# A change to a kernel

A Trainium2 kernel in Tile. Each change is traced through the code before it is run; then its result is given, and at the end why.

## The inputs

From the reference program:

~~~python
D_MODEL = 1024
BATCH = 1
SEQ = 512
DEPTH = 2
N_Q_HEADS = 8
N_KV_HEADS = 2
HEAD_DIM = 64
Q_GROUP = N_Q_HEADS // N_KV_HEADS
WINDOW = 128
BLOCK = 128
ROPE_THETA = 500000.0
ROT_DIM = HEAD_DIM // 4
ATTN_WIDTH = N_Q_HEADS * HEAD_DIM
KV_WIDTH = N_KV_HEADS * HEAD_DIM
NEG_INF = -1e30
CONV_WIDTH = D_MODEL // 2
CONV_K = 3
SSM_WIDTH = D_MODEL // 2
SSM_GROUP = 16
SSM_GROUPS = SSM_WIDTH // SSM_GROUP
SSM_STATE = 64
DT_MIN = 1e-3
DT_MAX = 1e-1
N_BRANCH = 3
GATE_WIDTH = N_BRANCH * D_MODEL
FFN_HIDDEN = -(-8 * D_MODEL // (3 * 256)) * 256
NORM_EPS = 1e-6
IN_SIZES = (ATTN_WIDTH, KV_WIDTH, KV_WIDTH, CONV_WIDTH, CONV_WIDTH, CONV_WIDTH, SSM_WIDTH, GATE_WIDTH)
IN_COLS = sum(IN_SIZES)
IN_SPLITS = tuple(int(v) for v in np.cumsum(IN_SIZES)[:-1])
kernel_name = "hybrid_gated_swa_conv_s5_block"
~~~

The reference program's inputs, by name, type and shape:

~~~text
x: float32 [1, 512, 1024]
norm_mix: float32 [2, 1024]
w_in: float32 [2, 1024, 5888]
b_gate: float32 [2, 3072]
attn_sinks: float32 [2, 8]
w_attn_o: float32 [2, 512, 1024]
conv_w: float32 [2, 3, 512]
w_conv_o: float32 [2, 512, 1024]
ssm_a_re: float32 [2, 32, 64]
ssm_a_im: float32 [2, 32, 64]
ssm_b_re: float32 [2, 32, 64, 16]
ssm_b_im: float32 [2, 32, 64, 16]
ssm_c_re: float32 [2, 32, 16, 64]
ssm_c_im: float32 [2, 32, 16, 64]
ssm_d: float32 [2, 512]
ssm_log_dt: float32 [2, 32]
w_ssm_glu: float32 [2, 512, 512]
w_ssm_o: float32 [2, 512, 1024]
w_mix_o: float32 [2, 1024, 1024]
norm_ffn: float32 [2, 1024]
w_ffn_in: float32 [2, 1024, 5632]
w_ffn_out: float32 [2, 2816, 1024]
norm_final: float32 [1024]
~~~

## The kernel

This version passes the check below. Parts that the changes do not touch are left out, as marked.

~~~python
from contextlib import ExitStack
import numpy as np
import concourse.bass as bass
import concourse.tile as tile
from concourse import mybir
from concourse._compat import with_exitstack
F32 = mybir.dt.float32
F32R = mybir.dt.float32r
I32 = mybir.dt.int32
AF = mybir.ActivationFunctionType
ALU = mybir.AluOpType
PSUM = bass.MemoryType.PSUM
P = 128
D = 1024
S = 512
DEPTH = 2
KT = D // P
NH = 8
NKV = 2
HD = 64
NB = S // P
ROT = 16
HALF = ROT // 2
THETA = 500000.0
CW = 512
GRP = 16
NSTATE = 64
TJ = 8
NCK = S // TJ
# ... lines 30 to 35 stand in the diff
V_FIN = DEPTH * V_LEN
V_ALL = V_FIN + 8
@with_exitstack
def hybrid_kernel(ctx, tc, xin, wst, vec, ssp, ssb, cst, out):
    nc = tc.nc
    V, A, T = nc.vector, nc.scalar, nc.tensor
    cp = ctx.enter_context(tc.tile_pool(name="cp", bufs=1))
    wp = ctx.enter_context(tc.tile_pool(name="wp", bufs=3))
    up = ctx.enter_context(tc.tile_pool(name="up", bufs=1))
    ap = ctx.enter_context(tc.tile_pool(name="ap", bufs=1))
# ... lines 46 to 79 stand in the diff
        T.matmul(o, wh, xl, start=False, stop=False)
        T.matmul(o, wl, xh, start=False, stop=stop)
    def gemm(o, w, kcols, xs):
        n = len(xs)
        for k in range(n):
            c = kcols(k)
            mm3(o, (w[0][:, c], w[1][:, c]), xs[k], k == 0, k == n - 1)
    def split(src, scale, shape=(P, S), hi=None, lo=None):
        if hi is None:
            hi, lo = u2(list(shape), F32R, "hi"), u2(list(shape), F32R, "lo")
        if scale is None:
            A.copy(hi, src)
            V.tensor_tensor(out=lo, in0=src, in1=hi.bitcast(F32), op=ALU.subtract)
        else:
            A.activation(hi, src, AF.Copy, scale=scale)
            V.scalar_tensor_tensor(
                out=lo, in0=src, scalar=scale, in1=hi.bitcast(F32), op0=ALU.mult, op1=ALU.subtract
            )
        return hi, lo
    def norm_accumulate(x, k, ssum):
        sq = u2([P, S], F32, "sq")
        A.activation(sq, x, AF.Square)
        if k == 0:
# ... lines 103 to 109 stand in the diff
        ms = small([P, NB], "n_ms")
        V.tensor_scalar(out=ms, in0=pm, scalar1=1.0 / D, scalar2=EPS, op0=ALU.mult, op1=ALU.add)
        hs = small([P, NB], "n_hs")
        V.tensor_scalar(out=hs, in0=ms, scalar1=-0.5, scalar2=None, op0=ALU.mult)
        half = small([P, NB], "n_half", I32)
        V.tensor_scalar(out=half, in0=ms.bitcast(I32), scalar1=1, scalar2=None, op0=ALU.logical_shift_right)
        y0 = small([P, NB], "n_y0", I32)
        V.tensor_scalar(out=y0, in0=half, scalar1=-1.0, scalar2=float(0x5F3759DF), op0=ALU.mult, op1=ALU.add)
        y = y0.bitcast(F32)
        for it in range(4):
            t = small([P, NB], f"n_t{it}")
            V.tensor_tensor(out=t, in0=y, in1=y, op=ALU.mult)
            V.tensor_tensor(out=t, in0=t, in1=hs, op=ALU.mult)
            yn = small([P, NB], f"n_y{it + 1}")
            V.scalar_tensor_tensor(out=yn, in0=t, scalar=1.5, in1=y, op0=ALU.add, op1=ALU.mult)
            y = yn
# ... lines 126 to 131 stand in the diff
        A.copy(rb, pr)
        r2 = None
# ... lines 134 to 167 stand in the diff
        else:
            V.tensor_scalar(out=out, in0=in0, scalar1=s1, scalar2=s2, op0=o0, op1=o1)
        return out
    def tt(out, a, b, op):
        V.tensor_tensor(out=out, in0=a, in1=b, op=op)
        return out
# ... lines 174 to 179 stand in the diff
        ts(k, x, factor, MAGIC, ALU.mult, ALU.add)
        k2 = tmp()
        ts(k2, k, MAGIC, None, ALU.subtract)
        return k2
    def exp_of(x0):
# ... lines 185 to 199 left out
    def sincos_of(y):
        k = round_of(y, 1.0 / (2 * np.pi))
        c1 = 6.28125
        c2 = 0.0019350051879882812
# ... lines 204 to 223 left out
    def double_angle(c, s):
        s2 = stt(tiny(), s, 2.0, c, ALU.mult, ALU.mult)
        t = tt(tmp(), s, s, ALU.mult)
        c2 = ts(tiny(), t, -2.0, 1.0, ALU.mult, ALU.add)
# ... lines 228 to 232 left out
    pw = cp.tile([P, 2, 9, LQ], F32, name="pw")
# ... lines 234 to 237 left out
    for lo_, hi_, by in ((2, 3, 1), (3, 5, 2), (5, 9, 4)):
        n = hi_ - lo_
        dst = [pw[:, i, lo_:hi_] for i in range(2)]
        src = [pw[:, i, lo_ - by : hi_ - by] for i in range(2)]
        m = [pw[:, i, by : by + 1].to_broadcast([P, n, LQ]) for i in range(2)]
        t1 = sp.tile([P, 4, LQ], F32, tag="pw_t1", bufs=1, name="pw_t1")
        t2 = sp.tile([P, 4, LQ], F32, tag="pw_t2", bufs=1, name="pw_t2")
# ... lines 245 to 257 left out
    f_re, f_im = tiny(), tiny()
    t = tt(tmp(), nre, a_re, ALU.mult)
    t2 = tt(tmp(), nim, a_im, ALU.mult)
    t = tt(tmp(), t, t2, ALU.add)
    tt(f_re, t, rden, ALU.mult)
    t = tt(tmp(), nim, a_re, ALU.mult)
# ... lines 264 to 324 stand in the diff
        tt(o_re, t1, t2, ALU.subtract)
        tt(t1, a[0], b[1], ALU.mult)
        tt(t2, a[1], b[0], ALU.mult)
        if neg_im:
# ... lines 329 to 349 stand in the diff
            for q in range(4):
                T.transpose(pv[:, q], xb[i][:, q].rearrange("p j h -> p (j h)"), ident)
# ... lines 352 to 374 stand in the diff
                q, g2 = g // 2, g % 2
                T.matmul(
# ... lines 377 to 405 stand in the diff
            for g2 in range(2):
                T.matmul(py[g2][:, q], mt[:, 2 * q + g2], ut[:, 2 * q + g2], start=True, stop=False)
            for i in range(2):
                for g2 in range(2):
                    rows = slice(g2 * 64, g2 * 64 + 64)
                    T.matmul(
                        py[g2][:, q, 1:NCK], cl[i][rows, q].rearrange("p j h -> p (j h)"),
                        xs[i][rows, q, 0 : NCK - 1], start=False, stop=(i == 1),
# ... lines 414 to 453 stand in the diff
            tt(td, h2, cs, ALU.mult)
# ... lines 455 to 461 stand in the diff
        qt = split(pq, None, shape=(P, 4, P))
        pk = auxps([P, NKV, P], "pkt")
        for j in range(NKV):
            T.transpose(pk[:, j], qkf[1][:, j * P : (j + 1) * P], ident)
        toks = slice(n * P, (n + 1) * P)
        ko = slice((n % 2) * P, (n % 2) * P + P)
# ... lines 468 to 474 stand in the diff
            for hp in range(2):
                for par in range(2):
                    rows = slice(64 * par, 64 * par + 64)
# ... lines 478 to 498 stand in the diff
                s_ = st[h // 2][:, h % 2, keys]
                A.activation(s_, s_, AF.Exp, scale=0.125, bias=nm[:, h : h + 1], accum_out=rs[:, h : h + 1])
            tt(rs, rs, es, ALU.add)
# ... lines 502 to 626 stand in the diff
            px = mmps([P, S], "px")
            gemm(px, w, lambda k: slice(k * P, (k + 1) * P), mg)
            xo = u2([P, S], F32, "xres")
            nc.sync.dma_start(xo, (xin if l == 0 else xspill)[:, m])
            tt(xo, xo, px, ALU.add)
# ... lines 632 to 638 stand in the diff
                [P, KT, S], F32, name="xspill"
            )
        xg, ssum = [], None
        for gi, (f0, f1) in enumerate(FGROUPS):
            hid = []
            for f in range(f0, f1):
# ... lines 645 to 651 stand in the diff
                tt(ub, pu, rb2, ALU.mult)
                stt(ga, th, 1.0, ga, ALU.add, ALU.mult)
                tt(ga, ga, ub, ALU.mult)
# ... lines 655 to 661 stand in the diff
                if gi == len(FGROUPS) - 1:
                    if last_layer:
                        ssum = norm_accumulate(xres[m], m, ssum)
                    else:
# ... lines 666 to 672 stand in the diff
        nc.sync.dma_start(out[:, m], y)
def _perm():
    o = np.arange(4)[:, None, None]
    h = np.arange(GRP)[None, :, None]
    g = np.arange(8)[None, None, :]
    return ((8 * o + g) * GRP + h).reshape(-1)
def _pkc(w, c0, c1):
    k = w.shape[0] // P
    return w[:, c0:c1].reshape(k, P, c1 - c0).transpose(1, 0, 2).reshape(P, -1)
def _weights(i):
    pm = _perm()
    chunks = []
    for l in range(DEPTH):
# ... lines 686 to 691 left out
        for kk in range(2):
            chunks.append(_pkc(w[kk * 512 : (kk + 1) * 512], OFF_K, OFF_K + 256))
        for m in range(4):
            for off in (OFF_CC, OFF_CX, OFF_CB):
                chunks.append(_pkc(w, off + m * P, off + (m + 1) * P))
# ... lines 697 to 709 stand in the diff
        for f0, f1 in FGROUPS:
            for f in range(f0, f1):
                chunks.append(_pkc(fi, f * P, (f + 1) * P))
                chunks.append(_pkc(fi, FFN + f * P, FFN + (f + 1) * P))
            for m in range(KT):
                chunks.append(_pkc(fo[f0 * P : f1 * P], m * P, (m + 1) * P))
    st = np.zeros((len(chunks), P, 1024), np.float32)
# ... lines 717 to 719 left out
def _layout(i):
# ... lines 721 to 724 left out
    vec = np.zeros((P, V_ALL), np.float32)
# ... lines 726 to 734 left out
    a["vec"] = vec
    ssp = np.zeros((P, 3, DEPTH * 16), np.float32)
    for n, name in enumerate(("ssm_a_re", "ssm_a_im")):
        ssp[:, n] = i[name].reshape(DEPTH, 16, 2, NSTATE).transpose(2, 3, 0, 1).reshape(P, -1)
# ... lines 739 to 749 stand in the diff
    own, before = (np.where(ok, 0.0, -8e30).astype(np.float32) for ok in (kj <= q, kj > q))
    mask = np.concatenate([own, before, own], 1)
    inv = (np.float32(THETA) ** (-np.arange(0, ROT, 2, dtype=np.float32) / np.float32(ROT))).astype(np.float32)
# ... lines 753 to 759 stand in the diff
    from concourse.bass_utils import run_bass_kernel_spmd
    arrays = _layout({k: np.asarray(v) for k, v in inputs.items()})
    nc = bacc.Bacc("TRN2", target_bir_lowering=False, num_devices=1)
    args = [
        nc.dram_tensor(n, arrays[n].shape, F32, kind="ExternalInput").ap()
        for n in ("xin", "wst", "vec", "ssp", "ssb", "cst")
# ... lines 766 to 772 stand in the diff
~~~

## The check

Each version is built for the chip and then run in the instruction-level simulator with its race detector on. The run must end, and the outputs must be finite and agree with the reference within bounds. A version can fail by a data race, a semaphore race, a deadlock, NaN or inf, wrong values, a read of memory that it has not written, or a refusal by the build. The simulator fills memory that was never written with NaN and refuses most reads of bytes that still belong to an earlier tile. Tile gives a tile its slot at its first write; tiles of one tag take their slots in the order in which the code first writes them, while other ready work may be reordered; a deadlock over slots is found when the kernel is built.

## Change 1, to the kernel above

~~~diff
--- before.py
+++ after.py
@@ -30,6 +30,8 @@
 FFN = 2816
 NFT = FFN // P
 EPS = 1e-6
+SSM_AT = [(0, 1, 13, 15, 17, 20, 29), (14, 15, 17, 19, 21, 24, 30), (18, 19, 21, 23, 25, 28, 31), (22, 23, 25, 27, 29, 32, 33)]
+ATT_AT, ATT_LAG = (0, 2, 4, 6, 8), 4
 FGROUPS = [(0, 8), (8, 16), (16, 22)]
 OFF_K, OFF_V, OFF_CB, OFF_CC, OFF_CX, OFF_U, OFF_G = 512, 640, 768, 1280, 1792, 2304, 2816
 V_NM, V_NF, V_BG, V_CW, V_SD, V_SK, V_LEN = 0, 8, 16, 40, 52, 56, 64
@@ -46,34 +48,51 @@
     sp = ctx.enter_context(tc.tile_pool(name="sp", bufs=2))
     ps = ctx.enter_context(tc.tile_pool(name="ps", bufs=1, space=PSUM))
     NU2 = 60
+    NWP, NRAW, AHEAD = 3, 2, 2
     def u2(shape, dt=F32, name="u2"):
         return up.tile(shape, dt, tag="u2", bufs=NU2, name=name)
     def mmps(shape, name):
-        return ps.tile(shape, F32, tag="mm", bufs=5, name=name)
+        return ps.tile(shape, F32, tag="mm", bufs=4, name=name)
     def auxps(shape, name):
-        return ps.tile(shape, F32, tag="aux", bufs=3, name=name)
+        return ps.tile(shape, F32, tag="aux", bufs=4, name=name)
     def small(shape, name, dt=F32, bufs=2):
         return sp.tile(shape, dt, tag=name, bufs=bufs, name=name)
     vecs = cp.tile([P, V_ALL], F32, name="vecs")
-    nc.sync.dma_start(vecs, vec)
-    csts = cp.tile([P, 4 * P + NB * ROT], F32, name="csts")
-    nc.sync.dma_start(csts, cst)
+    nc.scalar.dma_start(vecs, vec)
+    csts = cp.tile([P, 4 * P + NB * ROT + GRP], F32, name="csts")
     mask = csts[:, 0 : 3 * P]
     ident = csts[:, 3 * P : 4 * P]
-    rope = csts[:, 4 * P :].rearrange("p (n two e) -> p n two e", n=NB, two=2)
+    rope = csts[:, 4 * P : 4 * P + NB * ROT].rearrange("p (n two e) -> p n two e", n=NB, two=2)
+    same_h = csts[:, 4 * P + NB * ROT :]
     ones = cp.tile([P, P], F32, name="ones")
     nc.gpsimd.memset(ones, 1.0)
-    wnext = [0]
-    def chunk(n=1024):
-        i = wnext[0]
-        wnext[0] += 1
-        raw = wp.tile([P, 1024], F32, tag="raw", bufs=3, name="raw")
-        nc.sync.dma_start(raw[:, :n], wst[i, :, :n])
-        hi = wp.tile([P, 1024], F32R, tag="whi", bufs=3, name="whi")
+    sizes = []
+    for l in range(DEPTH):
+        sizes += [1024] * 22
+        for b in range(3):
+            sizes += [1024] * KT + [S] * 12 if b == 2 else [1024] * 2 + [S, 1024] * 6 + [S] * 2
+        sizes += [1024] * KT
+        for f0, f1 in FGROUPS:
+            sizes += [1024] * (2 * (f1 - f0)) + [(f1 - f0) * P] * KT
+    ready = []
+    loaded = [0]
+    def load_chunk(queue=nc.sync):
+        i = loaded[0]
+        if i == len(sizes):
+            return
+        loaded[0] += 1
+        n = sizes[i]
+        raw = wp.tile([P, 1024], F32, tag="raw", bufs=NRAW, name="raw")
+        queue.dma_start(raw[:, :n], wst[i, :, :n])
+        hi = wp.tile([P, 1024], F32R, tag="whi", bufs=NWP, name="whi")
+        lo = wp.tile([P, 1024], F32R, tag="wlo", bufs=NWP, name="wlo")
         A.copy(hi[:, :n], raw[:, :n])
-        lo = wp.tile([P, 1024], F32R, tag="wlo", bufs=3, name="wlo")
         V.tensor_tensor(out=lo[:, :n], in0=raw[:, :n], in1=hi[:, :n].bitcast(F32), op=ALU.subtract)
-        return hi, lo
+        ready.append((hi, lo))
+    def chunk():
+        while len(ready) <= AHEAD and loaded[0] < len(sizes):
+            load_chunk()
+        return ready.pop(0)
     def mm3(o, w, x, start, stop):
         (wh, wl), (xh, xl) = w, x
         T.matmul(o, wh, xh, start=start, stop=False)
@@ -103,7 +122,7 @@
             return sq
         V.tensor_tensor(out=ssum, in0=ssum, in1=sq, op=ALU.add)
         return ssum
-    def norm_scale(ssum, want_r2):
+    def norm_steps(ssum, want_r2, got):
         pm = auxps([P, NB], "pm")
         for i in range(NB):
             T.matmul(pm[:, i : i + 1], ssum[:, i * P : (i + 1) * P], ones[:, 0:1], start=True, stop=True)
@@ -126,6 +145,7 @@
         dg = u2([P, NB, P], F32, "dg")
         for i in range(NB):
             V.tensor_scalar(out=dg[:, i], in0=ident, scalar1=y[:, i : i + 1], scalar2=None, op0=ALU.mult)
+        yield
         pr = auxps([P, S], "pr")
         T.matmul(pr, ones, dg.rearrange("p n q -> p (n q)"), start=True, stop=True)
         rb = ap.tile([P, S], F32, tag="rb", bufs=2, name="rb")
@@ -134,34 +154,10 @@
         if want_r2:
             r2 = ap.tile([P, S], F32, tag="r2", bufs=1, name="r2")
             V.tensor_tensor(out=r2, in0=rb, in1=rb, op=ALU.mult)
-        return y, rb, r2
+        got += [y, rb, r2]
+        yield
     def vcol(l, base, i):
         return vecs[:, l * V_LEN + base + i : l * V_LEN + base + i + 1]
-    xg, ssum = [], None
-    xtiles = []
-    for k in range(KT):
-        x = u2([P, S], F32, "x")
-        nc.sync.dma_start(x, xin[:, k])
-        xg.append(split(x, vcol(0, V_NM, k)))
-        ssum = norm_accumulate(x, k, ssum)
-    rcol, rb, r2 = norm_scale(ssum, True)
-    NQ = 16
-    LQ = DEPTH * NQ
-    sspt = cp.tile([P, 3, LQ], F32, name="sspt")
-    nc.sync.dma_start(sspt, ssp)
-    ssbt = cp.tile([P, 4, DEPTH, NQ, GRP], F32, name="ssbt")
-    nc.sync.dma_start(ssbt, ssb)
-    hb = cp.tile([P, DEPTH, 24], F32, name="hb")
-    for l in range(DEPTH):
-        V.tensor_scalar(
-            out=hb[:, l], in0=vecs[:, l * V_LEN + V_BG : l * V_LEN + V_BG + 24], scalar1=0.5, scalar2=None, op0=ALU.mult
-        )
-    _n = [0]
-    def tiny(dt=F32, shape=(P, LQ)):
-        _n[0] += 1
-        return cp.tile(list(shape), dt, name=f"ssm_c{_n[0]}")
-    def tmp(dt=F32, shape=(P, LQ)):
-        return sp.tile(list(shape), dt, tag="ssm_tmp", bufs=8, name="ssm_tmp")
     def ts(out, in0, s1, s2, o0, o1=None):
         if s2 is None:
             V.tensor_scalar(out=out, in0=in0, scalar1=s1, scalar2=None, op0=o0)
@@ -174,6 +170,43 @@
     def stt(out, a, s, b, o0, o1):
         V.scalar_tensor_tensor(out=out, in0=a, scalar=s, in1=b, op0=o0, op1=o1)
         return out
+    KC = lambda k: slice(k * P, (k + 1) * P)
+    load_chunk(nc.scalar)
+    xt = [u2([P, S], F32, "x") for _ in range(KT)]
+    for k in range(KT):
+        nc.sync.dma_start(xt[k], xin[:, k])
+    xg = [split(xt[k], vcol(0, V_NM, k)) for k in range(KT)]
+    nc.sync.dma_start(csts, cst)
+    def u_products(ssum):
+        pus, got = [], []
+        norm = norm_steps(ssum, True, got)
+        for o in range(4):
+            w = chunk()
+            pu = mmps([P, S], "pu")
+            gemm(pu, w, KC, xg)
+            pus.append(pu)
+            if o >= 2:
+                next(norm)
+        return pus, got
+    ssum = None
+    for k in range(KT):
+        ssum = norm_accumulate(xt[k], k, ssum)
+    pus, rs_ = u_products(ssum)
+    NQ = 16
+    LQ = DEPTH * NQ
+    sspt = cp.tile([P, 3, LQ], F32, name="sspt")
+    nc.scalar.dma_start(sspt, ssp)
+    hb = cp.tile([P, DEPTH, 24], F32, name="hb")
+    sink8 = cp.tile([P, DEPTH, NH], F32, name="sink8")
+    for l in range(DEPTH):
+        ts(sink8[:, l], vecs[:, l * V_LEN + V_SK : l * V_LEN + V_SK + NH], 8.0, None, ALU.mult)
+        ts(hb[:, l], vecs[:, l * V_LEN + V_BG : l * V_LEN + V_BG + 24], 0.5, None, ALU.mult)
+    _n = [0]
+    def tiny(dt=F32, shape=(P, LQ)):
+        _n[0] += 1
+        return cp.tile(list(shape), dt, name=f"ssm_c{_n[0]}")
+    def tmp(dt=F32, shape=(P, LQ)):
+        return sp.tile(list(shape), dt, tag="ssm_tmp", bufs=8, name="ssm_tmp")
     MAGIC = 12582912.0
     def round_of(x, factor):
         k = tmp()
@@ -264,61 +297,19 @@
     t2 = tt(tmp(), nre, a_im, ALU.mult)
     t = tt(tmp(), t, t2, ALU.subtract)
     tt(f_im, t, rden, ALU.mult)
-    bb = [cp.tile([P, LQ, GRP], F32, name=f"bb{i}") for i in range(2)]
-    b_in = [ssbt[:, i].rearrange("p l q h -> p (l q) h") for i in range(2)]
-    c_in = [ssbt[:, 2 + i].rearrange("p l q h -> p (l q) h") for i in range(2)]
-    fb = [f.unsqueeze(2).to_broadcast([P, LQ, GRP]) for f in (f_re, f_im)]
-    bt = [u2([P, LQ, GRP], F32, "bt") for _ in range(2)]
-    tt(bt[0], b_in[0], fb[0], ALU.mult)
-    tt(bt[1], b_in[1], fb[1], ALU.mult)
-    tt(bb[0], bt[0], bt[1], ALU.subtract)
-    bt = [u2([P, LQ, GRP], F32, "bt") for _ in range(2)]
-    tt(bt[0], b_in[1], fb[0], ALU.mult)
-    tt(bt[1], b_in[0], fb[1], ALU.mult)
-    tt(bb[1], bt[0], bt[1], ALU.add)
     cph, sph = c1_, s1_
     r8 = er
     for _ in range(3):
         cph, sph = double_angle(cph, sph)
         r8 = tt(tiny(), r8, r8, ALU.mult)
-    bd = [cp.tile([P, 4, P], F32, name=f"bd{i}") for i in range(2)]
-    for b in bd:
-        nc.gpsimd.memset(b, 0.0)
+    bd = [cp.tile([P, 4 * 130], F32, name=f"bd{i}") for i in range(2)]
+    for b_ in bd:
+        nc.gpsimd.memset(b_, 0.0)
     kpad = cp.tile([P, 15 * GRP], F32, name="kpad")
     nc.gpsimd.memset(kpad[:, 0 : 7 * GRP], 0.0)
     vhl = [cp.tile([P, 2, NKV, 3 * HD], F32R, name=f"v{i}") for i in range(2)]
     for v in vhl:
         nc.gpsimd.memset(v.bitcast(F32), 0.0)
-    def ssm_tables(l):
-        tab = [[u2([P, 8, NCK], F32, "tab") for _ in range(2)] for _ in range(2)]
-        for half in range(2):
-            qs = slice(l * NQ + half * 8, l * NQ + half * 8 + 8)
-            tc_, tn_ = tab[half]
-            V.memset(tc_[:, :, 0:1], 1.0)
-            V.memset(tn_[:, :, 0:1], 0.0)
-            c, s = cph[:, qs], sph[:, qs]
-            n = 1
-            while n < NCK:
-                t1 = u2([P, 8, NCK], F32, "tabt")
-                t2 = u2([P, 8, NCK], F32, "tabt")
-                cb = c.unsqueeze(2).to_broadcast([P, 8, n])
-                sb = s.unsqueeze(2).to_broadcast([P, 8, n])
-                tt(t1[:, :, :n], tc_[:, :, :n], cb, ALU.mult)
-                tt(t2[:, :, :n], tn_[:, :, :n], sb, ALU.mult)
-                tt(tc_[:, :, n : 2 * n], t1[:, :, :n], t2[:, :, :n], ALU.subtract)
-                tt(t1[:, :, :n], tc_[:, :, :n], sb, ALU.mult)
-                tt(t2[:, :, :n], tn_[:, :, :n], cb, ALU.mult)
-                tt(tn_[:, :, n : 2 * n], t1[:, :, :n], t2[:, :, :n], ALU.add)
-                n *= 2
-                if n < NCK:
-                    s2 = small([P, 8], f"ph_s{n}", bufs=1)
-                    c2 = small([P, 8], f"ph_c{n}", bufs=1)
-                    stt(s2, s, 2.0, c, ALU.mult, ALU.mult)
-                    t = small([P, 8], "ph_t", bufs=2)
-                    tt(t, s, s, ALU.mult)
-                    ts(c2, t, -2.0, 1.0, ALU.mult, ALU.add)
-                    c, s = c2, s2
-        return tab
     def cplx(o_re, o_im, a, b, t1, t2, neg_im=False):
         tt(t1, a[0], b[0], ALU.mult)
         tt(t2, a[1], b[1], ALU.mult)
@@ -329,21 +320,77 @@
             stt(o_im, t1, -1.0, t2, ALU.mult, ALU.subtract)
         else:
             tt(o_im, t1, t2, ALU.add)
-    def ssm_octet(l, o, uperm, ut, tab, ysd):
+    def pair(name, n=2):
+        t = u2([P, n, 4, NCK], F32, name)
+        return [t[:, i] for i in range(n)]
+    def ssm_tables(l, store):
+        qs = slice(l * NQ, (l + 1) * NQ)
+        b_c = cp.tile([P, 4, NQ, GRP], F32, tag="b_c", name="b_c")
+        nc.gpsimd.dma_start(b_c, ssb[:, l])
+        bb = cp.tile([P, 2, NQ, GRP], F32, tag="bb", name="bb")
+        fb = [f[:, qs].unsqueeze(2).to_broadcast([P, NQ, GRP]) for f in (f_re, f_im)]
+        t1, t2 = [u2([P, NQ, GRP], F32, "bt") for _ in range(2)]
+        cplx(bb[:, 0], bb[:, 1], [b_c[:, 0], b_c[:, 1]], fb, t1, t2)
+        tab = cp.tile([P, 2, NQ, NCK], F32, tag="tab", name="tab")
+        store += [b_c, bb, tab]
+        yield
+        tc_, tn_ = tab[:, 0], tab[:, 1]
+        V.memset(tc_[:, :, 0:1], 1.0)
+        V.memset(tn_[:, :, 0:1], 0.0)
+        c, s = cph[:, qs], sph[:, qs]
+        n = 1
+        while n < NCK:
+            t1 = u2([P, NQ, 32], F32, "tabt")[:, :, :n]
+            t2 = u2([P, NQ, 32], F32, "tabt")[:, :, :n]
+            ang = [v.unsqueeze(2).to_broadcast([P, NQ, n]) for v in (c, s)]
+            cplx(tc_[:, :, n : 2 * n], tn_[:, :, n : 2 * n], [tc_[:, :, :n], tn_[:, :, :n]], ang, t1, t2)
+            n *= 2
+            if n < NCK:
+                s2, c2, t = small([P, NQ], "ph_s"), small([P, NQ], "ph_c"), small([P, NQ], "ph_t")
+                stt(s2, s, 2.0, c, ALU.mult, ALU.mult)
+                tt(t, s, s, ALU.mult)
+                ts(c2, t, -2.0, 1.0, ALU.mult, ALU.add)
+                c, s = c2, s2
+            if n in (16, 32):
+                yield
+        yield
+    def ssm_octet(l, o, ut, store, yso):
+        b_c, bb, tab = store
+        qs = slice(4 * o, 4 * o + 4)
         q0 = l * NQ + 4 * o
-        cl = [u2([P, 4, TJ, GRP], F32, "cl") for _ in range(2)]
-        t1 = u2([P, 4, TJ, GRP], F32, "clt")
-        t2 = u2([P, 4, TJ, GRP], F32, "clt")
-        xb = [u2([P, 4, TJ, GRP], F32, "xb") for _ in range(2)]
-        n = TJ
+        shape = [P, 4, TJ, GRP]
+        cl = [u2(shape, F32, "cl") for _ in range(2)]
+        t1, t2 = u2(shape, F32, "clt"), u2(shape, F32, "clt")
+        def powers(j0):
+            return [
+                pw[:, i, j0 : j0 + TJ, q0 : q0 + 4].rearrange("p j q -> p q j").unsqueeze(3).to_broadcast(shape)
+                for i in range(2)
+            ]
+        cplx(
+            cl[0], cl[1], [b_c[:, 2 + i, qs].unsqueeze(2).to_broadcast(shape) for i in range(2)], powers(0),
+            t1, t2, neg_im=True,
+        )
+        yield
+        xb = [u2(shape, F32, "xb") for _ in range(2)]
+        cplx(xb[0], xb[1], [bb[:, i, qs].unsqueeze(2).to_broadcast(shape) for i in range(2)], powers(1), t1, t2)
+        for i in range(2):
+            for g2 in range(2):
+                rows = slice(g2 * 64, g2 * 64 + 64)
+                dst = bd[i][rows].rearrange("p (q w) -> p q w", w=130)[:, :, 0:P]
+                A.copy(dst.rearrange("p q (h g) -> p q h g", g=8)[:, :, :, g2], bb[rows, i, qs])
+        yield
+        pk = auxps([P, P], "pk")
         for q in range(4):
-            pq = [pw[:, i, 0:n, q0 + q].unsqueeze(2).to_broadcast([P, n, GRP]) for i in range(2)]
-            cq = [c_in[i][:, q0 + q].unsqueeze(1).to_broadcast([P, n, GRP]) for i in range(2)]
-            cplx(cl[0][:, q], cl[1][:, q], cq, pq, t1[:, q], t2[:, q], neg_im=True)
-        for q in range(4):
-            pq = [pw[:, i, 1 : n + 1, q0 + q].unsqueeze(2).to_broadcast([P, n, GRP]) for i in range(2)]
-            bq = [bb[i][:, q0 + q].unsqueeze(1).to_broadcast([P, n, GRP]) for i in range(2)]
-            cplx(xb[0][:, q], xb[1][:, q], bq, pq, t1[:, q], t2[:, q])
+            for i in range(2):
+                T.matmul(
+                    pk, bd[i][:, q * P : (q + 1) * P], cl[i][:, q].rearrange("p j h -> p (j h)"),
+                    start=(q == 0 and i == 0), stop=(q == 3 and i == 1),
+                )
+        stt(kpad[:, 7 * GRP : 8 * GRP], same_h, vcol(l, V_SD, o), pk[:, 0:GRP], ALU.mult, ALU.add)
+        A.copy(kpad[:, 8 * GRP :], pk[:, GRP:])
+        mt = sp.tile([P, 8, P], F32, tag="mt", bufs=1, name="mt")
+        for jr in range(TJ):
+            nc.gpsimd.dma_start(mt[jr * GRP : (jr + 1) * GRP], kpad[:, jr * GRP : jr * GRP + P])
         vt = []
         for i in range(2):
             pv = auxps([P, 4, P], "pv")
@@ -352,23 +399,7 @@
             v = u2([P, 4, P], F32, "vt")
             A.copy(v, pv)
             vt.append(v)
-        for i in range(2):
-            for g2 in range(2):
-                rows = slice(g2 * 64, g2 * 64 + 64)
-                for q in range(4):
-                    dst = bd[i][rows, q].rearrange("p (h g) -> p h g", g=8)[:, :, 2 * q + g2]
-                    nc.any.tensor_copy(dst, bb[i][rows, q0 + q])
-        pk = auxps([P, P], "pk")
-        for q in range(4):
-            for i in range(2):
-                T.matmul(
-                    pk, bd[i][:, q], cl[i][:, q].rearrange("p j h -> p (j h)"),
-                    start=(q == 0 and i == 0), stop=(q == 3 and i == 1),
-                )
-        A.copy(kpad[:, 7 * GRP :], pk)
-        mt = sp.tile([P, 8, P], F32, tag="mt", bufs=1, name="mt")
-        for jr in range(TJ):
-            nc.gpsimd.dma_start(mt[jr * GRP : (jr + 1) * GRP], kpad[:, jr * GRP : jr * GRP + P])
+        yield
         pv = auxps([P, 2, 4, NCK], "pvv")
         for i in range(2):
             for g in range(8):
@@ -377,29 +408,23 @@
                     pv[g2 * 64 : g2 * 64 + 64, i, q], vt[i][:, q, g2 * 64 : g2 * 64 + 64], ut[:, g],
                     start=True, stop=True,
                 )
-        half, qh = o // 2, (o % 2) * 4
-        tcs = [tab[half][i][:, qh : qh + 4] for i in range(2)]
-        def s42(name):
-            t = u2([P, 2, 4, NCK], F32, name)
-            return t[:, 0], t[:, 1]
-        rt, w = s42("s_rw")
+        tcs = [tab[:, i, qs] for i in range(2)]
+        rt, w = pair("s_rw")
         A.copy(rt, r8[:, q0 : q0 + 4].unsqueeze(2).to_broadcast([P, 4, NCK]))
         V.memset(rt[:, :, 0:1], 0.0)
-        t1, t2 = s42("s_t")
-        z = s42("s_z")
-        tt(t1, pv[:, 0], tcs[0], ALU.mult)
-        tt(t2, pv[:, 1], tcs[1], ALU.mult)
-        tt(w, t1, t2, ALU.add)
+        t1, t2 = pair("s_t")
+        z = pair("s_z")
         f2 = lambda x: x.rearrange("p q c -> p (q c)")
-        V.tensor_tensor_scan(out=f2(z[0]), data0=f2(rt), data1=f2(w), initial=0.0, op0=ALU.mult, op1=ALU.add)
-        t1, t2 = s42("s_t")
-        tt(t1, pv[:, 1], tcs[0], ALU.mult)
-        tt(t2, pv[:, 0], tcs[1], ALU.mult)
-        tt(w, t1, t2, ALU.subtract)
-        V.tensor_tensor_scan(out=f2(z[1]), data0=f2(rt), data1=f2(w), initial=0.0, op0=ALU.mult, op1=ALU.add)
-        xs = s42("s_x")
-        t1, t2 = s42("s_t")
+        for i in range(2):
+            tt(t1, pv[:, i], tcs[0], ALU.mult)
+            tt(t2, pv[:, 1 - i], tcs[1], ALU.mult)
+            tt(w, t1, t2, ALU.subtract if i else ALU.add)
+            V.tensor_tensor_scan(
+                out=f2(z[i]), data0=f2(rt), data1=f2(w), initial=0.0, op0=ALU.mult, op1=ALU.add
+            )
+        xs = pair("s_x")
         cplx(xs[0], xs[1], z, tcs, t1, t2)
+        yield
         py = [auxps([P, 4, NCK], "py") for _ in range(2)]
         yj = u2([P, 8, NCK], F32, "yj")
         for q in range(4):
@@ -414,40 +439,43 @@
                     )
         for g2 in range(2):
             A.copy(yj.rearrange("p (q g2) c -> p q g2 c", g2=2)[:, :, g2], py[g2])
-        yp = u2([P, TJ, NCK], F32, "yp")
+        yd = u2([P, S], F32, "yd")
         for j in range(TJ):
-            nc.gpsimd.dma_start(yp[:, j], yj[j * GRP : (j + 1) * GRP])
-        yd = u2([P, S], F32, "yd")
-        stt(
-            yd.rearrange("p (c j) -> p j c", j=TJ), uperm, vcol(l, V_SD, o), yp, ALU.mult, ALU.add
-        )
+            nc.gpsimd.dma_start(yd[:, j * NCK : (j + 1) * NCK], yj[j * GRP : (j + 1) * GRP])
+        yield
         y2 = u2([P, S], F32, "y2")
         A.activation(y2, yd, AF.Square)
         ts(y2, y2, 0.044715, 1.0, ALU.mult, ALU.add)
         tt(y2, y2, yd, ALU.mult)
-        th = u2([P, S], F32, "th")
-        A.activation(th, y2, AF.Tanh, scale=float(np.sqrt(2.0 / np.pi)))
-        stt(ysd[o], th, 1.0, yd, ALU.add, ALU.mult)
-    def attention(l, n, qkb, kvb, kt, ot):
+        A.activation(y2, y2, AF.Tanh, scale=float(np.sqrt(2.0 / np.pi)))
+        stt(yd, y2, 1.0, yd, ALU.add, ALU.mult)
+        yield
+        yso[o] = (yd, split(yd, 0.5))
+        yield
+    def ssm_layer(l, uts, yso):
+        store = []
+        yield from ssm_tables(l, store)
+        octets = [ssm_octet(l, o, uts[o], store, yso) for o in range(4)]
+        for t in range(max(SSM_AT[3]) + 1):
+            for o in range(4):
+                if t in SSM_AT[o]:
+                    next(octets[o])
+            yield
+    def rows_of(n, pq, pkv, vs):
         qk = [u2([P, 8, HD], F32, "qr"), u2([P, 4, HD], F32, "kr")]
         r = rcol[:, n : n + 1]
-        A.activation(qk[0], qkb.rearrange("p (h d) -> p h d", d=HD), AF.Copy, scale=r)
-        kin = kvb[:, 0:P].rearrange("p (h d) -> p h d", d=HD)
+        A.activation(qk[0], pq.rearrange("p (h d) -> p h d", d=HD), AF.Copy, scale=r)
+        kin = pkv[:, 0:P].rearrange("p (h d) -> p h d", d=HD)
         for dup in range(2):
             A.activation(
                 qk[1].rearrange("p (h two) d -> p h two d", two=2)[:, :, dup], kin, AF.Copy, scale=r
             )
-        vin = kvb[:, P : 2 * P].rearrange("p (h d) -> p h d", d=HD)
-        vh, vl = vhl[0][:, n % 2, :, HD : 2 * HD], vhl[1][:, n % 2, :, HD : 2 * HD]
-        A.activation(vh, vin, AF.Copy, scale=r)
-        V.scalar_tensor_tensor(
-            out=vl, in0=vin, scalar=r, in1=vh.bitcast(F32), op0=ALU.mult, op1=ALU.subtract
-        )
+        A.activation(vs[:, n], pkv[:, P : 2 * P], AF.Copy, scale=r)
         for t_, nh in zip(qk, (8, 4)):
             cs = rope[:, n, 0].unsqueeze(1).to_broadcast([P, nh, HALF])
             sn = rope[:, n, 1].unsqueeze(1).to_broadcast([P, nh, HALF])
-            ta, tb = small([P, nh, HALF], f"ro_a{nh}", bufs=1), small([P, nh, HALF], f"ro_b{nh}", bufs=1)
-            td, te = small([P, nh, HALF], f"ro_c{nh}", bufs=1), small([P, nh, HALF], f"ro_d{nh}", bufs=1)
+            ta, tb = small([P, nh, HALF], f"ro_a{nh}"), small([P, nh, HALF], f"ro_b{nh}")
+            td, te = small([P, nh, HALF], f"ro_c{nh}"), small([P, nh, HALF], f"ro_d{nh}")
             h1, h2 = t_[:, :, 0:HALF], t_[:, :, HALF:ROT]
             tt(ta, h1, cs, ALU.mult)
             tt(tb, h2, sn, ALU.mult)
@@ -455,7 +483,8 @@
             tt(te, h1, sn, ALU.mult)
             tt(h1, ta, tb, ALU.subtract)
             tt(h2, td, te, ALU.add)
-        qkf = [t_.rearrange("p h d -> p (h d)") for t_ in qk]
+        return [t_.rearrange("p h d -> p (h d)") for t_ in qk]
+    def attention(l, n, qkf, vs, kt, ot):
         pq = auxps([P, 4, P], "pq")
         for j in range(4):
             T.transpose(pq[:, j], qkf[0][:, j * P : (j + 1) * P], ident)
@@ -468,7 +497,8 @@
         split(pk, None, hi=kt[0][:, :, ko], lo=kt[1][:, :, ko])
         keys = slice(0, P) if n == 0 else slice(0, 2 * P)
         msk = mask[:, (n % 2) * P : (n % 2) * P + 256]
-        for k in range(NKV):
+        yield
+        def scores(k):
             st = [u2([P, 2, 256], F32, "st") for _ in range(2)]
             m8 = small([P, 4], "at_m")
             pS = [auxps([P, 2, 256], "pS") for _ in range(2)]
@@ -478,21 +508,18 @@
                     w = [qt[i][rows, 2 * k + hp] for i in range(2)]
                     x = [kt[i][rows, k, keys] for i in range(2)]
                     mm3(pS[par][:, hp, keys], w, x, True, True)
-            for par in range(2):
-                tt(
-                    st[par][:, :, keys], pS[par][:, :, keys],
-                    msk[:, keys].unsqueeze(1).to_broadcast([P, 2, keys.stop]), ALU.add,
+            c = l * V_LEN + V_SK + 4 * k
+            for h in range(4):
+                V.tensor_tensor_reduce(
+                    out=st[h // 2][:, h % 2, keys], in0=pS[h // 2][:, h % 2, keys], in1=msk[:, keys], scale=1.0,
+                    scalar=sink8[:, l, 4 * k + h : 4 * k + h + 1], op0=ALU.add, op1=ALU.max,
+                    accum_out=m8[:, h : h + 1],
                 )
-                V.tensor_reduce(
-                    out=m8[:, 2 * par : 2 * par + 2], in_=st[par][:, :, keys],
-                    op=ALU.max, axis=mybir.AxisListType.X,
-                )
-            sink = vecs[:, l * V_LEN + V_SK + 4 * k : l * V_LEN + V_SK + 4 * k + 4]
+            sink = vecs[:, c : c + 4]
             nm = small([P, 4], "at_nm")
-            stt(nm, m8, 0.125, sink, ALU.mult, ALU.max)
+            ts(nm, m8, -0.125, None, ALU.mult)
             es = small([P, 4], "at_es")
-            tt(es, sink, nm, ALU.subtract)
-            ts(nm, nm, -1.0, None, ALU.mult)
+            tt(es, sink, nm, ALU.add)
             A.activation(es, es, AF.Exp)
             rs = small([P, 4], "at_rs")
             for h in range(4):
@@ -502,125 +529,172 @@
             V.reciprocal(rs, rs)
             for h in range(4):
                 s_ = st[h // 2][:, h % 2, keys]
-                ts(s_, s_, rs[:, h : h + 1], None, ALU.mult)
-            po = auxps([P, 2, P], "po")
-            first = True
+                A.activation(s_, s_, AF.Copy, scale=rs[:, h : h + 1])
+            return st
+        def turned(st):
+            pts = []
             for kb in range(1 if n == 0 else 2):
                 pT = auxps([P, 4, P], "pT")
                 for h in range(4):
                     T.transpose(pT[:, h], st[h // 2][:, h % 2, kb * P : (kb + 1) * P], ident)
-                pt = split(pT, None, shape=(P, 4, P))
+                pts.append(split(pT, None, shape=(P, 4, P)))
+            return pts
+        def values(k, pts):
+            po = auxps([P, 2, P], "po")
+            for kb, pt in enumerate(pts):
                 for par in range(2):
-                    vs = slice(HD, 3 * HD) if par == 0 else slice(0, 2 * HD)
-                    w = [vhl[i][:, kb, k, vs] for i in range(2)]
+                    c = slice(HD, 3 * HD) if par == 0 else slice(0, 2 * HD)
+                    w = [vhl[i][:, kb, k, c] for i in range(2)]
                     x = [pt[i][:, 2 * par : 2 * par + 2] for i in range(2)]
-                    last = (n == 0 or kb == 1) and par == 1
-                    mm3(po, w, x, first, last)
-                    first = False
+                    mm3(po, w, x, kb == 0 and par == 0, kb == len(pts) - 1 and par == 1)
             for j in range(2):
                 split(po[:, j], None, hi=ot[2 * k + j][0][:, toks], lo=ot[2 * k + j][1][:, toks])
+        st0 = scores(0)
+        yield
+        st1 = scores(1)
+        pt0 = turned(st0)
+        c = slice(HD, 2 * HD)
+        split(
+            vs[:, n].rearrange("p (k d) -> p k d", d=HD), None,
+            hi=vhl[0][:, n % 2, :, c], lo=vhl[1][:, n % 2, :, c],
+        )
+        yield
+        values(0, pt0)
+        pt1 = turned(st1)
+        yield
+        values(1, pt1)
+        yield
     for l in range(DEPTH):
-        uperm = []
+        if l > 0:
+            pus, rs_ = u_products(ssum)
+        rcol, rb, r2 = rs_
+        uts = []
         for o in range(4):
-            w = chunk()
-            pu = mmps([P, S], "pu")
-            gemm(pu, w, lambda k: slice(k * P, (k + 1) * P), xg)
             u = u2([P, TJ, NCK], F32, "uperm")
             tt(
-                u.rearrange("p j c -> p c j"), pu.rearrange("p (c j) -> p c j", j=TJ),
+                u.rearrange("p j c -> p c j"), pus[o].rearrange("p (c j) -> p c j", j=TJ),
                 rb.rearrange("p (c j) -> p c j", j=TJ), ALU.mult,
             )
-            uperm.append(u)
-        uts = []
-        for o in range(4):
             ut = u2([P, 8, NCK], F32, "ut")
             for jr in range(TJ):
-                nc.gpsimd.dma_start(ut[jr * GRP : (jr + 1) * GRP], uperm[o][:, TJ - 1 - jr])
+                nc.gpsimd.dma_start(ut[jr * GRP : (jr + 1) * GRP], u[:, TJ - 1 - jr])
             uts.append(ut)
+        yso = [None] * 4
+        side = [ssm_layer(l, uts, yso)]
+        def aside():
+            for g in list(side):
+                if next(g, "end") == "end":
+                    side.remove(g)
+        def run(units):
+            for _ in units:
+                aside()
         pq = [mmps([P, S], "pqb") for _ in range(NB)]
         for kk in range(4):
             w = chunk()
             for n in range(NB):
                 for k2 in range(2):
                     k = 2 * kk + k2
-                    xs = [xg[k][i][:, n * P : (n + 1) * P] for i in range(2)]
-                    wc = [w[i][:, k2 * S : (k2 + 1) * S] for i in range(2)]
-                    T.matmul(pq[n], xs[0], wc[0], start=(k == 0), stop=False)
-                    T.matmul(pq[n], xs[0], wc[1], start=False, stop=False)
-                    T.matmul(pq[n], xs[1], wc[0], start=False, stop=(k == KT - 1))
-        qsb = []
+                    mm3(
+                        pq[n], [xg[k][i][:, n * P : (n + 1) * P] for i in range(2)],
+                        [w[i][:, k2 * S : (k2 + 1) * S] for i in range(2)], k == 0, k == KT - 1,
+                    )
+            aside()
         wkv = [chunk(), chunk()]
+        vs = u2([P, NB, P], F32, "vs")
         kt = [ap.tile([P, NKV, 2 * P], F32R, tag=f"kt{i}", bufs=1, name=f"kt{i}") for i in range(2)]
         ot = [(u2([P, S], F32R, "oth"), u2([P, S], F32R, "otl")) for _ in range(4)]
+        blocks = []
         for n in range(NB):
-            pkv = mmps([P, 256], "pkv")
+            pkv = auxps([P, 256], "pkv")
             for k in range(KT):
-                xs = [xg[k][i][:, n * P : (n + 1) * P] for i in range(2)]
-                wc = [wkv[k // 4][i][:, (k % 4) * 256 : (k % 4) * 256 + 256] for i in range(2)]
-                T.matmul(pkv, xs[0], wc[0], start=(k == 0), stop=False)
-                T.matmul(pkv, xs[0], wc[1], start=False, stop=False)
-                T.matmul(pkv, xs[1], wc[0], start=False, stop=(k == KT - 1))
-            attention(l, n, pq[n], pkv, kt, ot)
+                c = slice((k % 4) * 256, (k % 4) * 256 + 256)
+                mm3(
+                    pkv, [xg[k][i][:, n * P : (n + 1) * P] for i in range(2)],
+                    [wkv[k // 4][i][:, c] for i in range(2)], k == 0, k == KT - 1,
+                )
+            blocks.append(attention(l, n, rows_of(n, pq[n], pkv, vs), vs, kt, ot))
+        def attention_layer():
+            for t in range(3 * ATT_LAG + ATT_AT[-1] + 1):
+                for n in range(NB):
+                    if t - ATT_LAG * n in ATT_AT:
+                        next(blocks[n])
+                yield
         cv = []
-        for m in range(4):
-            pc = []
-            for _ in range(3):
-                w = chunk()
-                p_ = mmps([P, S], "pc")
-                gemm(p_, w, lambda k: slice(k * P, (k + 1) * P), xg)
-                pc.append(p_)
-            z = u2([P, S], F32, "cz")
-            tt(z, pc[0], r2, ALU.mult)
-            tt(z, pc[1], z, ALU.mult)
-            y = u2([P, S], F32, "cy")
-            A.activation(y, z, AF.Copy, scale=vcol(l, V_CW, 2 * 4 + m))
-            stt(y[:, 1:], z[:, : S - 1], vcol(l, V_CW, 4 + m), y[:, 1:], ALU.mult, ALU.add)
-            stt(y[:, 2:], z[:, : S - 2], vcol(l, V_CW, m), y[:, 2:], ALU.mult, ALU.add)
-            tt(y, pc[2], y, ALU.mult)
-            tt(y, y, rb, ALU.mult)
-            cv.append(split(y, None))
+        def conv_units():
+            for m in range(4):
+                pc = []
+                for i in range(3):
+                    w = chunk()
+                    p_ = mmps([P, S], "pc")
+                    gemm(p_, w, KC, xg)
+                    pc.append(p_)
+                    if i < 2:
+                        yield
+                z = u2([P, S], F32, "cz")
+                tt(z, pc[0], r2, ALU.mult)
+                tt(z, pc[1], z, ALU.mult)
+                y = u2([P, S], F32, "cy")
+                A.activation(y, z, AF.Copy, scale=vcol(l, V_CW, 2 * 4 + m))
+                stt(y[:, 1:], z[:, : S - 1], vcol(l, V_CW, 4 + m), y[:, 1:], ALU.mult, ALU.add)
+                stt(y[:, 2:], z[:, : S - 2], vcol(l, V_CW, m), y[:, 2:], ALU.mult, ALU.add)
+                tt(y, pc[2], y, ALU.mult)
+                tt(y, y, rb, ALU.mult)
+                cv.append(split(y, None))
+                yield
         merged = [None] * KT
-        def branch(b, op, sink_fn):
+        mg = [None] * KT
+        def gate(b, m):
+            pg = mmps([P, S], "pg")
+            gemm(pg, chunk(), KC, xg)
+            g = u2([P, S], F32, "g")
+            tt(g, pg, rb, ALU.mult)
+            A.activation(g, g, AF.Tanh, scale=0.5, bias=hb[:, l, b * 8 + m : b * 8 + m + 1])
+            return g
+        def project(b, m, op, g):
+            py = mmps([P, S], "py")
+            gemm(py, chunk(), KC, op)
+            if merged[m] is None:
+                merged[m] = u2([P, S], F32, "merged")
+                stt(merged[m], g, 1.0, py, ALU.add, ALU.mult)
+                return
+            gv, pv = g, py
+            if b == 2:
+                gv = g.rearrange("p (c j) -> p c j", j=TJ)
+                pv = py.rearrange("p (j c) -> p c j", j=TJ)
+            stt(gv, gv, 1.0, pv, ALU.add, ALU.mult)
+            tt(merged[m], merged[m], g, ALU.add)
+            if b == 2:
+                mg[m] = split(merged[m], 0.5)
+        def branch_units(b, op):
+            before = None
+            for m in range(KT + 1):
+                g = gate(b, m) if m < KT else None
+                if before is not None:
+                    project(b, m - 1, op, before)
+                    yield
+                before = g
+        g2 = []
+        def gate_units():
             for m in range(KT):
-                if m % 2 == 0:
-                    wo = chunk()
-                wg = chunk()
-                pg = mmps([P, S], "pg")
-                gemm(pg, wg, lambda k: slice(k * P, (k + 1) * P), xg)
-                g = u2([P, S], F32, "g")
-                tt(g, pg, rb, ALU.mult)
-                A.activation(g, g, AF.Tanh, scale=0.5, bias=hb[:, l, b * 8 + m : b * 8 + m + 1])
-                py = mmps([P, S], "py")
-                gemm(py, wo, lambda k: slice(k * 256 + (m % 2) * P, k * 256 + (m % 2) * P + P), op)
-                if merged[m] is None:
-                    merged[m] = u2([P, S], F32, "merged")
-                    stt(merged[m], g, 1.0, py, ALU.add, ALU.mult)
-                else:
-                    stt(g, g, 1.0, py, ALU.add, ALU.mult)
-                    tt(merged[m], merged[m], g, ALU.add)
-                if sink_fn:
-                    sink_fn(m)
-        tab = ssm_tables(l)
-        branch(1, cv, None)
-        ysd = [u2([P, S], F32, "ysd") for _ in range(4)]
-        for o in range(4):
-            ssm_octet(l, o, uperm[o], uts[o], tab, ysd)
-        branch(0, ot, None)
-        yso = [split(ysd[o], 0.5) for o in range(4)]
+                g2.append(gate(2, m))
+                yield
+        side.insert(0, attention_layer())
+        run(conv_units())
+        run(branch_units(1, cv))
+        run(branch_units(0, ot))
+        run(gate_units())
+        while side:
+            aside()
         gl = []
         for m in range(4):
-            if m % 2 == 0:
-                wo = chunk()
             pz = mmps([P, S], "pz")
-            gemm(pz, wo, lambda k: slice(k * 256 + (m % 2) * P, k * 256 + (m % 2) * P + P), yso)
+            gemm(pz, chunk(), KC, [y[1] for y in yso])
             sg = u2([P, S], F32, "sg")
             A.activation(sg, pz, AF.Tanh, scale=0.5)
-            stt(sg, sg, 1.0, ysd[m], ALU.add, ALU.mult)
+            stt(sg, sg, 1.0, yso[m][0], ALU.add, ALU.mult)
             gl.append(split(sg, 0.25))
-        mg = [None] * KT
-        def sink_merge(m):
-            mg[m] = split(merged[m], 0.5)
-        branch(2, gl, sink_merge)
+        for m in range(KT):
+            project(2, m, gl, g2[m])
         xres, xg2, ssum = [], [], None
         for m in range(KT):
             w = chunk()
@@ -632,7 +706,8 @@
             xres.append(xo)
             xg2.append(split(xo, vcol(l, V_NF, m)))
             ssum = norm_accumulate(xo, m, ssum)
-        _, rb2, _ = norm_scale(ssum, False)
+        rs_ = []
+        norm2 = norm_steps(ssum, False, rs_)
         last_layer = l == DEPTH - 1
         if not last_layer:
             xspill = ctx.enter_context(tc.tile_pool(name="dr", bufs=1, space=bass.MemoryType.DRAM)).tile(
@@ -645,7 +720,10 @@
                 pg, pu = mmps([P, S], "pfg"), mmps([P, S], "pfu")
                 for p_ in (pg, pu):
                     w = chunk()
-                    gemm(p_, w, lambda k: slice(k * P, (k + 1) * P), xg2)
+                    gemm(p_, w, KC, xg2)
+                    if f == 0:
+                        next(norm2)
+                rb2 = rs_[1]
                 ga, ub, th = u2([P, S], F32, "ga"), u2([P, S], F32, "ub"), u2([P, S], F32, "th")
                 tt(ga, pg, rb2, ALU.mult)
                 A.activation(th, ga, AF.Tanh, scale=0.5)
@@ -655,7 +733,7 @@
                 hid.append(split(ga, 0.5))
             nk = f1 - f0
             for m in range(KT):
-                w = chunk(nk * P)
+                w = chunk()
                 px = mmps([P, S], "pfo")
                 gemm(px, w, lambda k: slice(k * P, (k + 1) * P), hid)
                 tt(xres[m], xres[m], px, ALU.add)
@@ -666,7 +744,10 @@
                         nc.sync.dma_start(xspill[:, m], xres[m])
                         xg.append(split(xres[m], vcol(l + 1, V_NM, m)))
                         ssum = norm_accumulate(xres[m], m, ssum)
-        rcol, rb, r2 = norm_scale(ssum, not last_layer)
+    rs_ = []
+    for _ in norm_steps(ssum, False, rs_):
+        pass
+    rb = rs_[1]
     for m in range(KT):
         y = u2([P, S], F32, "yout")
         stt(y, xres[m], vecs[:, V_FIN + m : V_FIN + m + 1], rb, ALU.mult, ALU.mult)
@@ -697,13 +778,15 @@
         wg = i["w_ssm_glu"][l][pm][:, pm]
         outs = {0: i["w_attn_o"][l], 1: i["w_conv_o"][l], 2: i["w_ssm_o"][l][pm]}
         for b in (1, 0, 2):
+            gates = [_pkc(w, OFF_G + b * D + m * P, OFF_G + b * D + (m + 1) * P) for m in range(KT)]
+            outp = [_pkc(outs[b], m * P, (m + 1) * P) for m in range(KT)]
             if b == 2:
-                for m in range(2):
-                    chunks.append(_pkc(wg, m * 256, (m + 1) * 256))
-            for m in range(KT):
-                if m % 2 == 0:
-                    chunks.append(_pkc(outs[b], m * P, (m + 2) * P))
-                chunks.append(_pkc(w, OFF_G + b * D + m * P, OFF_G + b * D + (m + 1) * P))
+                chunks += gates + [_pkc(wg, m * P, (m + 1) * P) for m in range(4)] + outp
+            else:
+                chunks.append(gates[0])
+                for m in range(KT - 1):
+                    chunks += [gates[m + 1], outp[m]]
+                chunks.append(outp[KT - 1])
         for m in range(KT):
             chunks.append(_pkc(i["w_mix_o"][l], m * P, (m + 1) * P))
         fi, fo = i["w_ffn_in"][l], i["w_ffn_out"][l]
@@ -739,11 +822,11 @@
     ld = np.repeat(i["ssm_log_dt"].reshape(DEPTH, 16, 2, 1), NSTATE, axis=3)
     ssp[:, 2] = ld.transpose(2, 3, 0, 1).reshape(P, -1)
     a["ssp"] = ssp
-    ssb = np.zeros((P, 4, DEPTH, 16, GRP), np.float32)
+    ssb = np.zeros((P, DEPTH, 4, 16, GRP), np.float32)
     for n, name in enumerate(("ssm_b_re", "ssm_b_im")):
-        ssb[:, n] = i[name].reshape(DEPTH, 16, 2, NSTATE, GRP).transpose(2, 3, 0, 1, 4).reshape(P, DEPTH, 16, GRP)
+        ssb[:, :, n] = i[name].reshape(DEPTH, 16, 2, NSTATE, GRP).transpose(2, 3, 0, 1, 4).reshape(P, DEPTH, 16, GRP)
     for n, name in enumerate(("ssm_c_re", "ssm_c_im")):
-        ssb[:, 2 + n] = i[name].reshape(DEPTH, 16, 2, GRP, NSTATE).transpose(2, 4, 0, 1, 3).reshape(P, DEPTH, 16, GRP)
+        ssb[:, :, 2 + n] = i[name].reshape(DEPTH, 16, 2, GRP, NSTATE).transpose(2, 4, 0, 1, 3).reshape(P, DEPTH, 16, GRP)
     a["ssb"] = ssb
     q = np.arange(P)[:, None]
     kj = np.arange(P)[None, :]
@@ -753,7 +836,7 @@
     ang = (np.arange(S, dtype=np.float32)[:, None] * inv[None, :]).astype(np.float64)
     rope = np.stack([np.cos(ang), np.sin(ang)], 1).astype(np.float32)
     rope = rope.reshape(NB, P, 2, HALF).transpose(1, 0, 2, 3).reshape(P, -1)
-    a["cst"] = np.concatenate([mask, np.eye(P, dtype=np.float32), rope], 1)
+    a["cst"] = np.concatenate([mask, np.eye(P, dtype=np.float32), rope, np.repeat(np.eye(GRP, dtype=np.float32), 8, 0)], 1)
     return a
 def kernel(**inputs):
     import concourse.bacc as bacc
@@ -766,7 +849,8 @@
     ]
     args.append(nc.dram_tensor("out", (P, KT, S), F32, kind="ExternalOutput").ap())
     with tile.TileContext(nc) as tc:
-        hybrid_kernel(tc, *args)
+        if True:
+            hybrid_kernel(tc, *args)
     r = run_bass_kernel_spmd(nc, [arrays], core_ids=[0])
     o = r.results[0]["out"]
     return np.ascontiguousarray(o.transpose(1, 0, 2).reshape(D, S).T)[None]
~~~

### Trace

1. Hunks in order.
   - Constants: adds SSM_AT, ATT_AT and ATT_LAG.
   - Pools: `mm` 5→4 banks, `aux` 3→4; csts widened by GRP; weight chunks loaded ahead (NWP 3, NRAW 2, AHEAD 2).
   - norm_scale becomes the generator norm_steps; x loading and u_products are rearranged; sspt moves to the scalar queue; sink8 is added.
   - ssbt, the resident bb and the old tables become per-layer b_c, bb and tab.
   - bd gets pitch 130; the D skip goes into kpad; yd is held as (j c).
   - ssm_octet and attention become generators; scores use tensor_tensor_reduce.
   - The layer body runs units with `aside()` between them.
   - Weight order, ssb layout and cst change on the host; the builder call gains `if True`.

2. Chunk order. Are sizes, host chunks and consumers in one order? Per layer 4 u + 4 q + 2 kv + 12 conv = 22. For b in (1, 0) the host emits g0, g1, o0, g2, o1, ..., g7, o6, o7, and sizes are `[1024] * 2 + [S, 1024] * 6 + [S] * 2`, 16 entries. branch_units takes gate 0, then gate 1 and project 0, up to project 7: the same order. For b=2 there are 8 gates, 4 glu chunks and 8 outputs; the conditional expression covers the whole sum, so 1024×8 and 512×12. Mix and FFN entries match. Consistent.

3. Weight slots. `wkv = [chunk(), chunk()]` holds a and b while c and d are loaded: four tiles for three whi slots. Does d lock up? d's first write needs a's slot, which the pkv matmuls free. Those need xg, a, b and aux banks, none needing d, and other ready work may pass the waiting copy. The next chunk takes b's slot in the same way. No cycle follows.

4. PSUM. pus holds four mm banks, then pq holds four after each pu is read by its `tt` into u. pkv now comes from aux and is drained by rows_of. mm and aux together take 8 banks, the PSUM size. The conv unit holds three pc banks of four, and FFN holds two. Each of the two pS tiles is a 512-fp32 bank of its own, one per row half, so the two row tiles never write one bank at the same time, as the Trainium skill's page "PSUM — Partial Sum Buffer" requires.

5. bd pitch. The write address is 130q + 8h + g2; the read block starts at 128q, so the relative column is 8h + 2q + g2, at most 127. For q=3, h=15, g2=1 the address is 511, inside 520. Other positions keep the memset zero. The view is sound.

6. The skip in kpad: same_h row p has a one at column p//8, and pk's row index is h*8+g, so lag 0 gets D on the diagonal. `stt` reads one PSUM input, pk, which is legal. kpad columns 112..127 and 128..239 are written, and 0..111 are memset. Then yd is (j c), and project for b=2 reads py as `"p (j c) -> p c j"` against g as (c j). The token order is restored.

7. Octet timing. Seven yields, seven entries each. bd: octet 0 writes at t=1, reads at 13; octet 1 writes at 15, reads at 17; octet 3 writes at 23, reads at 25. mt with one buffer: octet 0's py reads at 17, before octet 1's mt write at 17, because the inner loop goes o=0 first. Tables have four yields (start, n=16, n=32, end), matching the four `aside()` calls of the pq loop. This closes.

8. Attention timing. Five yields per block, at t = 4n + (0, 2, 4, 6, 8).
   - kt: block 2's first step at t=8 overwrites half 0; block 1's scores(1), at t=8, are issued first as n ascends.
   - vhl: block 2's store at t=12 overwrites half 0, after block 1's values(1), also at t=12 and earlier in the loop.
   - Block 3: kt at 12, scores(0) at 14, scores(1) and turned(st0) at 16, values(0) at 18, values(1) at 20.
   
   The half buffers are safe.

9. Is attention complete before `run(branch_units(0, ot))` reads ot? attention_layer is inserted into side just before the runs and advances one t per `aside()`. `run` calls it once per yield.
   - conv_units: per m, two yields at `if i < 2` and one after `cv.append`; 3×4 = 12, giving t=0..11.
   - branch_units(1, cv): m=0 has before None and does not yield; m=1..8 yield, 8 in all, giving t=12..19.
   - No other aside comes between. Twenty steps have run; the generator needs `range(3 * 4 + 8 + 1)` = 21.

10. Follow branch_units(0, ot): its first trip does gate 0, gate 1, then `project(b, m - 1, op, before)` with m-1=0, and only then yields. project runs `gemm(py, chunk(), KC, op)` over all four ot pairs, all 512 columns. Block 3's values(1) at t=20 writes `ot[2 * k + j]` for k=1: ot[2] and ot[3], hi and lo, columns 384..511. That write is issued after project 0's matmuls in the code. So those reads precede any write of the bytes by this tile. Blocks 0 to 2 have given ot[2] and ot[3] slots at t=8, but their last 128 columns still hold a former u2 tenant's data or the never-written fill. Tile's dependency from the later split is only write-after-read, which cannot put the write first. The fault holds on every schedule, in layer 0.

11. Does an earlier step save it? rows_of and the pq loop advance side before attention is inserted, so they do not count. `while side: aside()` comes after gate_units, too late. ot[0] and ot[1] are complete: values(0) of block 3 ran at t=18. The finding stands for k=2 and 3 of project 0.

12. Other places. tensor_tensor_reduce: sink8 = 8·sink seeds the maximum, nm = -0.125·max, es = exp(sink + nm), in agreement with the old form; in0 is PSUM and in1 SBUF, so one PSUM input. cplx operands have three free dimensions, and the Trainium skill's DVE scalar-operands page lists tensor_tensor as three 3-D patterns. SBUF: weight pool -4 KiB, cp about +2.2 KiB, rotary temporaries +1.5 KiB; no growth. The u2 tag runs near its 60 slots around t=12..19 (about 58 by a rough count); the estimate shows no certain overrun, so a slot deadlock is possible but not established.

13. Weighing: the certain fault is project 0 of branch 0 reading columns 384..511 of ot[2] and ot[3] one unit before block 3's values(1) writes them. A build refusal or a u2 slot cycle would come earlier but is only possible. The forecast is a refused read of bytes that this tile has not written.

Verdict before the run: it reads memory that it has not written, or goes out of bounds (chance of passing: 5 in 100).

### Result

The version read memory that it had not written, or went out of bounds.

~~~text
RuntimeError: Attempt to read data for sbuf tensor oth_806 (id: 223) accessed memory that's potentially conflicting with
  - cy_1146 (line 53, id: 285)
~~~

## Trying a fix

Step 10 found it: `oth_806` (id 223) is a hi half of `ot` read in unwritten columns, and `cy_1146` (id 285, line 53) is another `u2` tile on those bytes. Block 3's values(1) must precede the twentieth `aside()`'s end; moving `ATT_AT`'s last offset to 7 supplies that.

~~~diff
--- before.py
+++ after.py
@@ -32,5 +32,5 @@
 EPS = 1e-6
 SSM_AT = [(0, 1, 13, 15, 17, 20, 29), (14, 15, 17, 19, 21, 24, 30), (18, 19, 21, 23, 25, 28, 31), (22, 23, 25, 27, 29, 32, 33)]
-ATT_AT, ATT_LAG = (0, 2, 4, 6, 8), 4
+ATT_AT, ATT_LAG = (0, 2, 4, 6, 7), 4
 FGROUPS = [(0, 8), (8, 16), (16, 22)]
 OFF_K, OFF_V, OFF_CB, OFF_CC, OFF_CX, OFF_U, OFF_G = 512, 640, 768, 1280, 1792, 2304, 2816
~~~

Block 3's last unit now runs at t=19, the last of the 12 + 8 steps before `branch_units(0, ot)`, so every column of `ot` is written first. Offset 7 still follows `turned(st1)` at 6 and precedes the next block's store into the other `vhl` half at 4n+8. The probabilities are freed a step earlier, so `u2` pressure should not grow. The `aux` order shifts, but its tiles stay within one unit. A wrong value hidden behind the first fault remains the main risk. Chance of passing: 85 in 100.

The patched version passed the check.

The run confirms that finishing block 3 at t=19 puts every write of `ot` before the first read of it; the patched version was not run on a chip. The patch cures the fault at its source. It keeps attention and the octets as timed steps beside the other units and gives up only the last unit's spacing: `values(1, pt1)` now follows `turned(st1)` by one step, not two. No step is to spare, and no printed line ties the offsets to the number of yields.

## Why change 1 failed

The rule is the check's: most reads of bytes that still belong to an earlier tile are refused, this one among them. In the passing kernel before the change, every `attention(...)` call ran whole before `branch(0, ot, None)`. By the code a chip would be harmed (not run): the matmuls are issued before the write, so a stale quarter of an earlier tile would enter the products.

The trace in hindsight. The forecast was right. Steps 9 and 10 decided it, and the recount of the advances agrees. Step 11 is false in "rows_of and the pq loop advance side": `rows_of` never calls `aside()`; only the `pq` loop does, four times. Step 10 is false in "Blocks 0 to 2 have given ot[2] and ot[3] slots at t=8": only block 0's `values(1)` runs there; those of blocks 1 and 2 write at t = 12 and 16. Step 12's "about 58" slots was a guess; reaching the simulator settles that no slot deadlock was found in the build, and the patched version has none. Step 10's "never-written fill" alternative is settled by the message: an earlier tile's bytes.

To carry over. When a change interleaves a producer as timed steps advanced by a consumer's yields, count the advances made before each of the consumer's reads, noting work done before its first yield, and compare that with the step of the producer's last write to the bytes that the read needs.
